# A change to a kernel

A Trainium2 kernel in raw Bass. Each change is traced through the code before it is run; then its result is given, and at the end why.

## The inputs

From the reference program:

~~~python
D_MODEL = 1024
BATCH = 1
SEQ = 256
DEPTH = 2
HEAD_DIM = 64
POOL_WINDOWS = (2, 4, 8, 16)
POOL_GROUPS = 4
POOL_GROUP_DIM = 64
POOL_WIDTH = POOL_GROUPS * POOL_GROUP_DIM
DIFF_HEADS = 4
DIFF_V_DIM = 2 * HEAD_DIM
DIFF_QK_WIDTH = DIFF_HEADS * 2 * HEAD_DIM
DIFF_WIDTH = DIFF_HEADS * DIFF_V_DIM
SB_HEADS = 4
SB_WIDTH = SB_HEADS * HEAD_DIM
FOX_HEADS = 4
FOX_WIDTH = FOX_HEADS * HEAD_DIM
N_BRANCHES = 4
BRANCH_WIDTHS = (POOL_WIDTH, DIFF_WIDTH, SB_WIDTH, FOX_WIDTH)
MIX_WIDTH = POOL_WIDTH + DIFF_WIDTH + SB_WIDTH + FOX_WIDTH
IN_SPLITS = (POOL_WIDTH,
             DIFF_QK_WIDTH, DIFF_QK_WIDTH, DIFF_WIDTH,
             SB_WIDTH, SB_WIDTH, SB_WIDTH,
             FOX_WIDTH, FOX_WIDTH, FOX_WIDTH, FOX_HEADS,
             N_BRANCHES * D_MODEL)
D_IN = sum(IN_SPLITS)
D_FF = -(-(8 * D_MODEL) // (3 * 256)) * 256
Q_BLOCK = 128
ROPE_THETA = 10000.0
NORM_EPS = 1e-6
kernel_name = 'hybrid_gated_parallel_mixers'
_drawn_inputs = setup_inputs
def setup_inputs(seed: int = 0) -> dict:
    key = jax.random.key(seed)
    ks = jax.random.split(key, 22)
    branch_row_scale = jnp.concatenate(
        [jnp.full((w,), w ** -0.5, jnp.float32) for w in BRANCH_WIDTHS])[:, None]
    return {
        'x': _normal(ks[0], (BATCH, SEQ, D_MODEL), 1.0),
        'attn_norm': 1.0 + _normal(ks[1], (DEPTH, D_MODEL), 0.02),
        'ffn_norm': 1.0 + _normal(ks[2], (DEPTH, D_MODEL), 0.02),
        'w_in': _normal(ks[3], (DEPTH, D_MODEL, D_IN), D_MODEL ** -0.5),
        'b_gate': _normal(ks[4], (DEPTH, N_BRANCHES, D_MODEL), 0.1),
        'b_forget': 3.0 + _normal(ks[5], (DEPTH, FOX_HEADS), 0.5),
        'pool_w': _normal(ks[6], (DEPTH, POOL_GROUPS, POOL_GROUP_DIM, POOL_GROUP_DIM), POOL_GROUP_DIM ** -0.5),
        'pool_scale': 1.0 + _normal(ks[7], (DEPTH, POOL_WIDTH), 0.02),
        'diff_q_norm': 1.0 + _normal(ks[8], (DEPTH, HEAD_DIM), 0.02),
        'diff_k_norm': 1.0 + _normal(ks[9], (DEPTH, HEAD_DIM), 0.02),
        'diff_subln': 1.0 + _normal(ks[10], (DEPTH, DIFF_V_DIM), 0.02),
        'lam_q1': _normal(ks[11], (DEPTH, HEAD_DIM), 0.1),
        'lam_k1': _normal(ks[12], (DEPTH, HEAD_DIM), 0.1),
        'lam_q2': _normal(ks[13], (DEPTH, HEAD_DIM), 0.1),
        'lam_k2': _normal(ks[14], (DEPTH, HEAD_DIM), 0.1),
        'fox_q_norm': 1.0 + _normal(ks[15], (DEPTH, HEAD_DIM), 0.02),
        'fox_k_norm': 1.0 + _normal(ks[16], (DEPTH, HEAD_DIM), 0.02),
        'w_branch': _normal(ks[17], (DEPTH, MIX_WIDTH, D_MODEL), 1.0) * branch_row_scale,
        'w_out': _normal(ks[18], (DEPTH, D_MODEL, D_MODEL), D_MODEL ** -0.5),
        'w_ffn_up': _normal(ks[19], (DEPTH, D_MODEL, 2 * D_FF), D_MODEL ** -0.5),
        'w_ffn_down': _normal(ks[20], (DEPTH, D_FF, D_MODEL), D_FF ** -0.5),
    }
def setup_inputs(seed=0):
    import zlib
    import numpy as np
    out = dict(_drawn_inputs(seed))
    spreads = {}
    factors = {'ffn_norm': 3.148,
     'pool_scale': 4.962,
     'diff_q_norm': 5.343,
     'diff_k_norm': 5.142,
     'diff_subln': 5.259,
     'lam_q1': 2.732,
     'lam_q2': 2.81,
     'lam_k2': 2.675,
     'fox_q_norm': 8.0,
     'fox_k_norm': 8.0}
    for name, (base, spread) in spreads.items():
        noise = np.random.default_rng([zlib.crc32(name.encode()), seed]).standard_normal(out[name].shape)
        drawn = base * np.exp(spread * noise) if base else spread * noise
        out[name] = __import__('jax').numpy.asarray(drawn.astype(out[name].dtype))
    for name, factor in factors.items():
        out[name] = (out[name] * factor).astype(out[name].dtype)
    return out
~~~

## The kernel

This version passes the check below. Parts that the changes do not touch are left out, as marked.

~~~python
import math
from contextlib import ExitStack
import numpy as np
import concourse.bass as bass
from concourse import mybir
F32 = mybir.dt.float32
F32R = mybir.dt.float32r
BF16 = mybir.dt.bfloat16
I32 = mybir.dt.int32
ALU = mybir.AluOpType
ACT = mybir.ActivationFunctionType
AX_X = mybir.AxisListType.X
P = 128
TT = 2
SEQ = TT * P
DEPTH = 2
D = 1024
KD = D // P
HD = 64
NC = 512
# ... lines 21 to 25 left out
LINE = 2048
# ... lines 27 to 38 left out
ITEMS += [(("gate", g), "w_in", [(OFF["gate"] + g * NC, NC)], KD) for g in range(8)]
KB = [range(0, 2), range(2, 6), range(6, 8), range(8, 10)]
ITEMS += [(("branch", j, n), "w_branch", [(j * NC, NC)], KB[n]) for j in range(2) for n in range(4)]
ITEMS += [(("out", j), "w_out", [(j * NC, NC)], KD) for j in range(2)]
NPAIR = 5
for _p in range(NPAIR):
    ITEMS += [(("ffg", _p), "w_up", [(_p * NC, NC)], KD), (("ffu", _p), "w_up", [(D_FF + _p * NC, NC)], KD)]
ITEMS += [("fflast", "w_up", [(NPAIR * NC, 256), (D_FF + NPAIR * NC, 256)], KD)]
ITEMS += [(("down", j), "w_down", [(j * NC, NC)], KF) for j in range(2)]
# ... lines 48 to 79 left out
AHEAD = 4
assert (OFF["gate"] + 8 * NC, U) == (7428, 144)
# ... lines 82 to 91 left out
_PE = [(0, "tr_norm", "attn", 0, 1),
# ... lines 93 to 97 left out
_PE += [(50, "tr_diff", 0), (51, "tr_diff", 1),
        (B0 + 8, "tr_merged", 0), (O0 + 2, "tr_merged", 1),
        (F0, "tr_norm", "ffn", 0, 1)]
# ... lines 101 to 106 left out
PE_MID = {0: [("tr_norm", "attn", 1, 0), ("tr_norm", "attn", 1, 1)],
          F0 - 4: [("tr_norm", "ffn", 0, 0)],
          F0: [("tr_norm", "ffn", 1, 0), ("tr_norm", "ffn", 1, 1)]}
PE_NEXT = ("tr_norm", "attn", 0, 0)
QK_BANKS = {"dq": "TO", "dk": "AB"}
def stage_parts(stage, *args):
    if stage == "tr_norm":
        which, t, b = args
        return [((stage, which, t, b), "ABTO"[2 * t + b])]
# ... lines 116 to 143 left out
STAGE_EVENTS = [e for e, _ in stage_parts(*PE_NEXT)]
# ... lines 145 to 148 left out
_SV = [(0, "norm_evac", "attn", 0, 0), (0, "norm_evac", "attn", 0, 1), (0, "squares", "attn", 0), (0, "residual", "down", 1, 1), (0, "gain", "attn", 1, 1),
       (1, "norm_evac", "attn", 1, 0), (1, "norm_evac", "attn", 1, 1), (1, "squares", "attn", 1),
# ... lines 151 to 176 left out
_SV += [(LAST["fflast"] + 1, "ff_gate", NPAIR), (LAST["fflast"] + 1, "ff_up", NPAIR),
        (LAST["fflast"] + 3, "act_evac", NPAIR),
        (U - 3, "residual", "down", 0, 0), (U - 3, "gain", "attn", 0, 0),
        (U - 3, "residual", "down", 0, 1), (U - 3, "gain", "attn", 0, 1),
        (U - 1, "residual", "down", 1, 0), (U - 1, "gain", "attn", 1, 0)]
# ... lines 182 to 184 left out
def evac_events():
    out = []
    for s in _ORDER:
        if s[0] == "norm_evac":
            out += [("norm", *s[1:])]
# ... lines 190 to 231 left out
def build(nc, x, attn_norm, ffn_norm, w_in, b_gate, w_branch, w_out, w_ffn_up, w_ffn_down, consts, params, out):
# ... lines 233 to 239 left out
    with ExitStack() as ctx:
# ... lines 241 to 243 left out
        first_turn = {(*kind, t, b): 2 * b + t + 1 for kind in (("tr_norm", "attn"), ("norm", "attn"))
# ... lines 245 to 251 left out
        def nth(semaphore, layer, event):
            order_in_layer = event_order[id(semaphore)]
            if layer == 0 and event in first_turn:
                return first_turn[event]
            return layer * len(order_in_layer) + order_in_layer[event]
        def sem(name):
            return ctx.enter_context(nc.semaphore(name))
        raw = sb("raw", [P, RAW, 2, NC], align=LINE)
        w_hi = sb("w_hi", [P, RING, 2, NC], F32R, align=LINE)
        w_lo = sb("w_lo", [P, RING, 2, NC], F32R, align=LINE)
        x_sb = sb("x_sb", [P, TT, D])
        hT = [sb("hT_hi", [P, KD, SEQ], F32R, align=LINE), sb("hT_lo", [P, KD, SEQ], F32R, align=LINE)]
# ... lines 264 to 267 left out
        bias = sb("bias", [P, 2, NC])
# ... lines 269 to 279 left out
        gain_column = sb("gain_column", [P, KD])
# ... lines 281 to 284 left out
        y_norm = {"attn": sb("y_attn", [P, TT]), "ffn": sb("y_ffn", [P, TT])}
# ... lines 286 to 320 left out
        def hn(t):
            return wide[:, t, 0:D]
        gain_row = {"ffn": wide[:, 0, D:2 * D], "attn": wide[:, 1, D:2 * D]}
# ... lines 324 to 332 left out
        bulk = ctx.enter_context(nc.psum_tensor("bulk", [P, 2, TT, NC], F32))
        bankAB = ctx.enter_context(nc.psum_tensor("bankAB", [P, 2, NC], F32))
        bankT = ctx.enter_context(nc.psum_tensor("bankT", [P, NC], F32))
        bankO = ctx.enter_context(nc.psum_tensor("bankO", [P, NC], F32))
        bank = {"A": bankAB[:, 0, :], "B": bankAB[:, 1, :], "T": bankT[:, :], "O": bankO[:, :]}
        y_attn, y_ffn = y_norm["attn"], y_norm["ffn"]
# ... lines 339 to 345 left out
        stage_done = signal("stage_done", STAGE_EVENTS)
        evacs = evac_events()
        lhs_hi = signal("lhs_hi", evacs)
# ... lines 349 to 353 left out
        gain_column_ready = sem("gain_column_ready")
        gain_loaded = {"attn": sem("attn_gain_loaded"), "ffn": sem("ffn_gain_loaded")}
# ... lines 356 to 396 left out
        sumsq = {w: signal(f"sumsq_{w}", [(t, j) for t in range(TT) for j in range(2)]) for w in ("attn", "ffn")}
        hn_ready = {w: signal(f"hn_ready_{w}", [(t, j) for t in range(TT) for j in range(2)]) for w in ("attn", "ffn")}
        y_ready = {w: signal(f"y_ready_{w}", ["y"]) for w in ("attn", "ffn")}
# ... lines 400 to 417 left out
        def _(sp):
# ... lines 419 to 433 left out
            def load_x(t, j):
                half = slice(j * NC, (j + 1) * NC)
# ... lines 436 to 445 left out
            for layer in range(DEPTH):
                for u in range(U):
                    if u in BIAS_AT:
# ... lines 449 to 453 left out
                        sp.dma_start(bias[:, g % 2, :], b_gate[layer, g // 2, (g % 2) * NC:(g % 2 + 1) * NC]
                                     .partition_broadcast(P)).then_inc(bias_loaded[g % 2], 16)
                    if u == O0 + 5:
# ... lines 457 to 459 left out
                        if layer + 1 < DEPTH:
                            sp.dma_start(gain_row["attn"], attn_norm[layer + 1].partition_broadcast(P)) \
                                .then_inc(gain_loaded["attn"], 16)
# ... lines 463 to 474 left out
            for t in range(TT):
                for j in range(2):
                    half = slice(j * NC, (j + 1) * NC)
# ... lines 478 to 481 left out
        def _(pool):
# ... lines 483 to 493 left out
            for layer in range(DEPTH):
# ... lines 495 to 534 left out
                for j in range(2):
                    for n in range(1, 4):
                        for t in range(TT):
                            pool.wait_ge(gated, nth(gated, layer, (j, n, t)))
                            m = merged(t)[:, j * NC:(j + 1) * NC]
                            ins = pool.tensor_tensor(m, m, wide[:, t, n * D + j * NC:n * D + (j + 1) * NC], ALU.add)
# ... lines 541 to 546 left out
        def _(act):
# ... lines 548 to 552 left out
            def split_hi(g):
                layer, u = divmod(g, U)
                width = sum(w for _, w in ITEMS[UNITS[u][0]][2])
                loaded[g % RAW] += 16 * len(ITEMS[UNITS[u][0]][2])
                act.wait_ge(raw_loaded[g % RAW], loaded[g % RAW])
                if g >= RING:
                    act.wait_ge(unit_done, nth(unit_done, *divmod(g - RING, U)))
                act.activation(w_hi[:, g % RING, :, 0:width], raw[:, g % RAW, :, 0:width], ACT.Copy).then_inc(hi_ready, 1)
            def lhs_part(layer, event, dst, src, scale=None):
                ins = act.activation(dst, src, ACT.Copy) if scale is None else act.activation(dst, src, ACT.Copy, scale=scale)
                ins.then_inc(lhs_hi, 1)
            def row_squares(layer, which, t):
                for j in range(2):
# ... lines 566 to 571 left out
                    act.activation(scratch(t, 2 + j), x_sb[:, t, j * NC:(j + 1) * NC],
                                   ACT.Square, accum_out=ssq[:, t, j:j + 1]).then_inc(sumsq[which], 1)
            def norm_evac(layer, which, t, b):
                act.wait_ge(stage_done, nth(stage_done, layer, ("tr_norm", which, t, b)))
                lhs_part(layer, ("norm", which, t, b), hT[0][:, 4 * b:4 * b + 4, t * P:(t + 1) * P],
                         bank["ABTO"[2 * t + b]].rearrange("p (k q) -> p k q", k=4))
            def head_squares(layer, which, item, c0, width, copy_to=None):
                for t in range(TT):
                    wait_item(act, layer, item, t)
                    src = item_bank(layer, ITEM_AT[item], t)
                    if copy_to is not None:
                        act.activation(copy_to[:, t, :], src[:, 256 - c0:512 - c0], ACT.Copy, scale=y_attn[:, t:t + 1]) \
                            .then_inc(v_ready, 1)
                    act.activation(scratch(t, SQ, width), src[:, c0:c0 + width], ACT.Square).then_inc(squares, 1)
            def qk_norm(layer, which):
                if which == "dk":
                    act.wait_ge(stage_done, nth(stage_done, layer, ("tr_ss", 1)))
                else:
                    act.wait_ge(sumsq["attn"], nth(sumsq["attn"], layer, (1, 1)))
                head_squares(layer, which, which, 0, 512)
            def fox_forget(layer):
# ... lines 593 to 596 left out
                act.activation(e, a, ACT.Exp, scale=-1.0).then_inc(act_step, 1)
# ... lines 598 to 602 left out
            def qk_evac(layer, which):
                for t in range(TT):
                    act.wait_ge(stage_done, nth(stage_done, layer, ("tr_qk", which, t)))
                    act.activation(
                        qT[which][0][:, :, t * P:(t + 1) * P], bank[QK_BANKS[which][t]].rearrange("p (h q) -> p h q", h=4),
                        ACT.Copy, scale=HD ** -0.5 if which == "dq" else 1.0).then_inc(qkT_hi, 1)
            def pool_evac_a(layer):
                act.wait_ge(stage_done, nth(stage_done, layer, ("pool_a",)))
                act.activation(pooledT, bank["O"], ACT.Copy).then_inc(pooled, 1)
            def pool_evac_b(layer):
                act.wait_ge(stage_done, nth(stage_done, layer, ("pool_b",)))
                for pr in range(2):
                    lhs_part(layer, ("pool", pr), oT[0][:, pr, :], bank["T"][:, pr * SEQ:(pr + 1) * SEQ], psc[:, pr:pr + 1])
            def ss(layer):
                act.wait_ge(y_ready["attn"], nth(y_ready["attn"], layer, "y"))
                for t in range(TT):
                    wait_item(act, layer, "ss", t)
                    src = item_bank(layer, ITEM_AT["ss"], t)
                    act.activation(scratch(t, SQ), src, ACT.Copy, scale=y_attn[:, t:t + 1]).then_inc(ss_staged, 1)
            def ss_evac(layer):
                for t in range(TT):
                    act.wait_ge(stage_done, nth(stage_done, layer, ("tr_ss", t)))
                    src = bank["TO"[t]].rearrange("p (k q) -> p k q", k=4)
                    act.activation(sT[0][:, 0:2, t * P:(t + 1) * P], src[:, 0:2, :], ACT.Copy, scale=HD ** -0.5)
                    act.activation(sT[0][:, 2:4, t * P:(t + 1) * P], src[:, 2:4, :], ACT.Copy).then_inc(sT_hi, 1)
            def dv(layer):
                for t in range(TT):
                    wait_item(act, layer, "dv", t)
                    act.activation(v_d[:, t, :], item_bank(layer, ITEM_AT["dv"], t), ACT.Copy, scale=y_attn[:, t:t + 1]) \
                        .then_inc(v_ready, 1)
            def pf(layer):
                for t in range(TT):
                    act.wait_ge(forget_in, nth(forget_in, layer, t))
                    act.activation(pool_u[t], item_bank(layer, ITEM_AT["pf"], t)[:, 0:256], ACT.Copy,
                                   scale=y_attn[:, t:t + 1]).then_inc(u_ready, 1)
            def sb_logs(layer, pair):
                act.wait_ge(stage_done, nth(stage_done, layer, ("sb_scores", pair)))
                act.activation(sb1[:, :, :], bankAB[:, :, 0:384], ACT.Abs).then_inc(act_step, 1)
                act.wait_ge(act_step, count_step())
                act.activation(sb2[:, :, :], sb1[:, :, :], ACT.Exp, scale=-1.0).then_inc(act_step, 1)
                act.wait_ge(act_step, count_step())
                act.activation(sb1[:, :, :], sb2[:, :, :], ACT.Ln, bias=1.0).then_inc(sb_ln, 1)
            def sb_split(layer, pair):
                act.wait_ge(sb_sp, nth(sb_sp, layer, pair))
                act.activation(softplus[0][:, :, :], sb2[:, :, :], ACT.Copy).then_inc(sb_hi, 1)
            def sb_weights(layer, pair):
                act.wait_ge(stage_done, nth(stage_done, layer, ("sb_sums", pair)))
                act.activation(sb1[:, :, :], bankAB[:, :, 0:384], ACT.Exp).then_inc(sb_w, 1)
            def sb_evac(layer, pair):
                act.wait_ge(stage_done, nth(stage_done, layer, ("sb_out", pair)))
                lhs_part(layer, ("sb", pair), oT[0][:, 6 + pair, :], bank["O"][:, 0:SEQ])
            def svfq(layer):
                act.wait_ge(normed, nth(normed, layer, ("dk", 1)))
                head_squares(layer, "fq", "svfq", 256, 256, v_s)
            def fkfv(layer):
                act.wait_ge(normed, nth(normed, layer, ("fq", 1)))
                head_squares(layer, "fk", "fkfv", 0, 256, v_f)
            def fox_evac(layer, which):
                for t in range(TT):
                    act.wait_ge(stage_done, nth(stage_done, layer, ("tr_fox", which, t)))
                    act.activation(
                        qT[which][0][0:HD + 2, :, t * P:(t + 1) * P], bank["AB"[t]][0:HD + 2, :].rearrange("p (h q) -> p h q", h=4),
                        ACT.Copy).then_inc(qkT_hi, 1)
            def softmax(layer, kind, h):
                act.wait_ge(maxed, nth(maxed, layer, (kind, h)))
                if (kind, h) != jobs[0]:
                    act.wait_ge(probs_ready, nth(probs_ready, layer, jobs[jobs.index((kind, h)) - 1]))
                maps = [("A", 0), ("B", 1)] if kind == "diff" else [("AB"[h % 2], 0)]
                for b, m in maps:
                    act.activation(expd[:, m, 0:256], bank[b][:, 0:256], ACT.Exp, bias=nmx[:, m:m + 1],
                                   accum_out=den[:, m:m + 1])
                    last = act.activation(expd[:, m, 256:384], bank[b][:, 256:384], ACT.Exp, bias=nmx[:, 2 + m:3 + m],
                                          accum_out=den[:, 2 + m:3 + m])
                last.then_inc(exped, 1)
            def probs_evac(layer, kind, h):
                act.wait_ge(stage_done, nth(stage_done, layer, ("tr_probs", kind, h)))
                act.activation(probsT[:, :], bank["T"][:, 0:384], ACT.Copy).then_inc(probsT_ready, 1)
            def pv_evac(layer, kind, h):
                if kind == "fox":
                    act.wait_ge(stage_done, nth(stage_done, layer, ("pv", kind, h)))
                    r = (h % 2) * HD
                    lhs_part(layer, ("fox", h), oT[0][r:r + HD, 8 + h // 2, :], bank["O"][r:r + HD, 0:SEQ])
            def diff_evac(layer, t):
                act.wait_ge(stage_done, nth(stage_done, layer, ("tr_diff", t)))
                lhs_part(layer, ("diff", t), oT[0][:, 2:6, t * P:(t + 1) * P],
                         bank["TO"[t]].rearrange("p (h q) -> p h q", h=4), gsub)
            def sigmoid(layer, n, t):
                act.wait_ge(gate_ready, nth(gate_ready, layer, (2 * n + 1, t)))
                g = wide[:, t, n * D:(n + 1) * D]
                act.activation(g, g, ACT.Sigmoid).then_inc(gate_open, 1)
            def merged_evac(layer, j):
                for t in range(TT):
                    act.wait_ge(stage_done, nth(stage_done, layer, ("tr_merged", j, t)))
                    lhs_part(layer, ("merged", j, t), hT[0][:, 4 * j:4 * j + 4, t * P:(t + 1) * P],
                             bank[("AB", "TO")[j][t]].rearrange("p (k q) -> p k q", k=4))
            def ff_gate(layer, p):
                item, width = (("ffg", p), NC) if p < NPAIR else ("fflast", 256)
                if p == 0:
                    act.wait_ge(y_ready["ffn"], nth(y_ready["ffn"], layer, "y"))
                for t in range(TT):
                    wait_item(act, layer, item, t)
                    if p >= 2:
                        act.wait_ge(ff_ready, nth(ff_ready, layer, (p - 2, t)))
                    act.activation(ff_tmp(t, p, width), item_bank(layer, ITEM_AT[item], t)[:, 0:width],
                                   ACT.Sigmoid, scale=y_ffn[:, t:t + 1]).then_inc(ff_sig, 1)
            def act_evac(layer, p):
                blocks = 4 if p < NPAIR else 2
                for t in range(TT):
                    act.wait_ge(stage_done, nth(stage_done, layer, ("tr_act", p, t)))
                    lhs_part(layer, ("act", p, t), aT[0][:, 4 * p:4 * p + blocks, t * P:(t + 1) * P],
                             bank[("AB", "TO")[p % 2][t]][:, 0:blocks * P].rearrange("p (k q) -> p k q", k=blocks))
            def nothing(*_):
                pass
            stages = dict(residual=nothing, gain=nothing, squares=row_squares, norm_ffn=nothing, norm_evac=norm_evac,
                          qk_norm=qk_norm, lambda_sums=lambda_sums, lambdas=nothing, pf=pf, sb_split=sb_split, maxima=nothing,
                          fox_forget=fox_forget, qk_evac=qk_evac, cum_evac=nothing, pool_evac_a=pool_evac_a,
                          pool_evac_b=pool_evac_b, ss=ss, ss_evac=ss_evac, sb_logs=sb_logs, svfq=svfq,
                          sb_weights=sb_weights, sb_evac=sb_evac, fox_evac=fox_evac, fkfv=fkfv, dv=dv,
# ... lines 721 to 739 stand in the diff
                    if g < 2 and stage in ("norm_evac", "gain"):
                        continue
                    stages[stage](layer, *args)
                if u == 2:
                    act.preload_act_table_set("natural_log_exp_and_others")
                if g + AHEAD < DEPTH * U:
                    split_hi(g + AHEAD)
        @block.vector
        def _(vec):
            steps = [0]
            def count_step():
                steps[0] += 1
                return steps[0]
            def split_lo(g):
                layer, u = divmod(g, U)
                width = sum(w for _, w in ITEMS[UNITS[u][0]][2])
                vec.wait_ge(hi_ready, nth(hi_ready, layer, u))
                vec.tensor_tensor(w_lo[:, g % RING, :, 0:width], raw[:, g % RAW, :, 0:width],
                                  w_hi[:, g % RING, :, 0:width].bitcast(F32), ALU.subtract).then_inc(lo_ready, 1)
            def lhs_rest(layer, event, dst, src, high, scale=None):
                vec.wait_ge(lhs_hi, nth(lhs_hi, layer, event))
                if scale is None:
                    ins = vec.tensor_tensor(dst, src, high.bitcast(F32), ALU.subtract)
                else:
                    ins = vec.scalar_tensor_tensor(out=dst, in0=src, scalar=scale, in1=high.bitcast(F32),
                                                   op0=ALU.mult, op1=ALU.subtract)
                ins.then_inc(lhs_lo, 1)
            m_, h_, y_, a_ = (stat[:, 20 * i:20 * i + 20] for i in range(4))
            def rsqrt(n):
                m, h, y, a = m_[:, 0:n], h_[:, 0:n], y_[:, 0:n], a_[:, 0:n]
                vec.tensor_scalar(h, m, -0.5, None, ALU.mult)
                vec.tensor_scalar(y.bitcast(I32), m.bitcast(I32), -0.5, RSQRT_MAGIC, ALU.mult, ALU.add).then_inc(vec_step, 1)
                vec.wait_ge(vec_step, count_step())
                for _ in range(3):
                    vec.tensor_tensor(a, y, y, ALU.mult).then_inc(vec_step, 1)
                    vec.wait_ge(vec_step, count_step())
                    vec.tensor_tensor(a, a, h, ALU.mult).then_inc(vec_step, 1)
                    vec.wait_ge(vec_step, count_step())
                    vec.scalar_tensor_tensor(out=y, in0=a, scalar=1.5, in1=y, op0=ALU.add, op1=ALU.mult) \
                        .then_inc(vec_step, 1)
                    vec.wait_ge(vec_step, count_step())
            def mean_square(which, layer, n):
                vec.wait_ge(sumsq[which], nth(sumsq[which], layer, (1, 1)))
                vec.tensor_tensor(m_[:, n:n + TT], ssq[:, :, 0], ssq[:, :, 1], ALU.add).then_inc(vec_step, 1)
                vec.wait_ge(vec_step, count_step())
                vec.tensor_scalar(m_[:, n:n + TT], m_[:, n:n + TT], 1.0 / D, EPS, ALU.mult, ALU.add).then_inc(vec_step, 1)
                vec.wait_ge(vec_step, count_step())
            def residual(layer, which, t, j):
                if layer < 0:
                    return
                wait_item(vec, layer, (which, j), t)
                xs = x_sb[:, t, j * NC:(j + 1) * NC]
                vec.tensor_tensor(xs, item_bank(layer, ITEM_AT[(which, j)], t), xs, ALU.add) \
                    .then_inc(x_out if which == "out" else x_down, 1)
            def gain(layer, which, t, j):
                if layer == DEPTH:
                    return
                half = slice(j * NC, (j + 1) * NC)
                if which == "ffn":
                    vec.wait_ge(x_out, nth(x_out, layer, (t, j)))
                else:
                    vec.wait_ge(x_down, nth(x_down, layer - 1, (t, j)))
                vec.wait_ge(gain_loaded[which], 16 * (layer + (which == "ffn")))
                vec.tensor_tensor(hn(t)[:, half], x_sb[:, t, half], gain_row[which][:, half], ALU.mult) \
                    .then_inc(hn_ready[which], 1)
            def norm_ffn(layer):
                mean_square("ffn", layer, 0)
                rsqrt(TT)
                vec.tensor_copy(y_ffn[:, :], y_[:, 0:TT]).then_inc(y_ready["ffn"], 1)
                vec.wait_ge(y_ready["ffn"], nth(y_ready["ffn"], layer, "y"))
            def norm_evac(layer, which, t, b):
                lhs_rest(layer, ("norm", which, t, b), hT[1][:, 4 * b:4 * b + 4, t * P:(t + 1) * P],
                         bank["ABTO"[2 * t + b]].rearrange("p (k q) -> p k q", k=4),
                         hT[0][:, 4 * b:4 * b + 4, t * P:(t + 1) * P])
            def head_norm(layer, which, item, c0, heads):
                width, n = heads * HD, TT * heads
                if which == "dq":
                    mean_square("attn", layer, n)
                    vec.tensor_scalar(eps_heads[:, :], m_[:, n:n + TT], EPS, None, ALU.mult)
                for t in range(TT):
# ... lines 820 to 835 left out
                if which == "dq":
                    vec.tensor_copy(y_attn[:, :], y_[:, n:n + TT]).then_inc(y_ready["attn"], 1)
                    vec.wait_ge(y_ready["attn"], nth(y_ready["attn"], layer, "y"))
# ... lines 839 to 867 left out
            def cum_evac(layer):
                vec.wait_ge(stage_done, nth(stage_done, layer, ("cum",)))
# ... lines 870 to 872 left out
            def pool_evac_b(layer):
                vec.wait_ge(lhs_hi, nth(lhs_hi, layer, ("pool", 1)))
# ... lines 875 to 918 left out
            def maxima(layer, kind, h):
                vec.wait_ge(stage_done, nth(stage_done, layer, ("scores", kind, h)))
# ... lines 921 to 932 left out
            def softmax(layer, kind, h):
                vec.wait_ge(exped, nth(exped, layer, (kind, h)))
                if (kind, h) != jobs[0]:
                    before = jobs[jobs.index((kind, h)) - 1]
                    vec.wait_ge(stage_done, nth(stage_done, layer, ("tr_probs", *before)))
# ... lines 938 to 957 left out
            def pv_evac(layer, kind, h):
                if kind == "diff":
                    vec.wait_ge(stage_done, nth(stage_done, layer, ("pv", kind, h)))
                    vec.tensor_copy(o_d[:, :, h, :], bank["O"][:, 0:SEQ].rearrange("p (t d) -> p t d", t=TT)) \
                        .then_inc(o_d_ready, 1)
                else:
                    r = (h % 2) * HD
                    lhs_rest(layer, ("fox", h), oT[1][r:r + HD, 8 + h // 2, :], bank["O"][r:r + HD, 0:SEQ],
                             oT[0][r:r + HD, 8 + h // 2, :])
            def diff_norm(layer):
                vec.wait_ge(o_sq, nth(o_sq, layer, "squares"))
                for t in range(TT):
                    ins = vec.reduce_sum(m_[:, 4 * t:4 * t + 4], scratch(t, TB).rearrange("p (h d) -> p h d", h=4), AX_X)
                ins.then_inc(vec_step, 1)
                vec.wait_ge(vec_step, count_step())
                vec.tensor_scalar(m_[:, 0:8], m_[:, 0:8], 1.0 / P, EPS, ALU.mult, ALU.add).then_inc(vec_step, 1)
                vec.wait_ge(vec_step, count_step())
                rsqrt(8)
                for t in range(TT):
                    last = vec.tensor_tensor(o_d[:, t, :, :], o_d[:, t, :, :],
                                             y_[:, 4 * t:4 * t + 4].unsqueeze(2).broadcast_to([P, 4, P]), ALU.mult)
                last.then_inc(o_normed, 1)
            def diff_evac(layer, t):
                lhs_rest(layer, ("diff", t), oT[1][:, 2:6, t * P:(t + 1) * P],
                         bank["TO"[t]].rearrange("p (h q) -> p h q", h=4), oT[0][:, 2:6, t * P:(t + 1) * P], gsub)
            def gate(layer, g):
                if g == 1:
                    vec.wait_ge(rotated, nth(rotated, layer, ("fk", 1)))
                for t in range(TT):
                    wait_item(vec, layer, ("gate", g), t)
                    vec.wait_ge(bias_loaded[g % 2], 16 * (4 * layer + g // 2 + 1))
                    vec.scalar_tensor_tensor(out=wide[:, t, g * NC:(g + 1) * NC], in0=item_bank(layer, ITEM_AT[("gate", g)], t),
                                             scalar=y_attn[:, t:t + 1], in1=bias[:, g % 2, :], op0=ALU.mult,
                                             op1=ALU.add).then_inc(gate_ready, 1)
            def branch(layer, j, n):
                for t in range(TT):
                    wait_item(vec, layer, ("branch", j, n), t)
                    vec.wait_ge(gate_open, nth(gate_open, layer, (n, t)))
                    g = wide[:, t, n * D + j * NC:n * D + (j + 1) * NC]
                    vec.tensor_tensor(g, item_bank(layer, ITEM_AT[("branch", j, n)], t), g, ALU.mult).then_inc(gated, 1)
            def merged_evac(layer, j):
                for t in range(TT):
                    lhs_rest(layer, ("merged", j, t), hT[1][:, 4 * j:4 * j + 4, t * P:(t + 1) * P],
                             bank[("AB", "TO")[j][t]].rearrange("p (k q) -> p k q", k=4),
                             hT[0][:, 4 * j:4 * j + 4, t * P:(t + 1) * P])
            def ff_gate(layer, p):
                item, width = (("ffg", p), NC) if p < NPAIR else ("fflast", 256)
                for t in range(TT):
                    vec.wait_ge(ff_sig, nth(ff_sig, layer, (p, t)))
                    s = ff_tmp(t, p, width)
                    vec.scalar_tensor_tensor(out=s, in0=item_bank(layer, ITEM_AT[item], t)[:, 0:width], scalar=y_ffn[:, t:t + 1],
                                             in1=s, op0=ALU.mult, op1=ALU.mult).then_inc(ff_gated, 1)
            def ff_up(layer, p):
                item, c0, width = (("ffu", p), 0, NC) if p < NPAIR else ("fflast", 256, 256)
                for t in range(TT):
                    wait_item(vec, layer, item, t)
                    vec.wait_ge(ff_gated, nth(ff_gated, layer, (p, t)))
                    if p >= 2:
                        vec.wait_ge(stage_done, nth(stage_done, layer, ("tr_act", p - 2, t)))
                    vec.scalar_tensor_tensor(out=ff_act(t, p, width), in0=item_bank(layer, ITEM_AT[item], t)[:, c0:c0 + width],
                                             scalar=y_ffn[:, t:t + 1], in1=ff_tmp(t, p, width), op0=ALU.mult,
                                             op1=ALU.mult).then_inc(ff_ready, 1)
            def act_evac(layer, p):
                blocks = 4 if p < NPAIR else 2
                for t in range(TT):
                    dst = slice(4 * p, 4 * p + blocks)
                    lhs_rest(layer, ("act", p, t), aT[1][:, dst, t * P:(t + 1) * P],
                             bank[("AB", "TO")[p % 2][t]][:, 0:blocks * P].rearrange("p (k q) -> p k q", k=blocks),
                             aT[0][:, dst, t * P:(t + 1) * P])
            def nothing(*_):
                pass
            stages = dict(residual=residual, gain=gain, squares=nothing, norm_ffn=norm_ffn, norm_evac=norm_evac,
                          qk_norm=qk_norm, lambda_sums=lambda_sums, lambdas=lambdas, pf=pf_items, sb_split=sb_split, maxima=maxima,
                          fox_forget=fox_forget, qk_evac=qk_evac, cum_evac=cum_evac, pool_evac_a=nothing,
                          pool_evac_b=pool_evac_b, ss=nothing, ss_evac=ss_evac, sb_logs=sb_logs, svfq=svfq,
                          sb_weights=nothing, sb_evac=sb_evac, fox_evac=fox_evac, fkfv=fkfv, dv=nothing,
                          softmax=softmax, probs_evac=nothing, pv_evac=pv_evac, diff_norm=diff_norm,
                          diff_evac=diff_evac, gate=gate, sigmoid=nothing, branch=branch,
                          merged_evac=merged_evac, ff_gate=ff_gate, ff_up=ff_up, act_evac=act_evac)
            vec.memset(warm[:, :], 0.0).then_inc(warm_ready, 1)
# ... lines 1038 to 1061 stand in the diff
                split_lo(g)
            for g in range(DEPTH * U):
                layer, u = divmod(g, U)
                if g == FIRST["dk"]:
                    vec.wait_ge(consts_loaded, 16)
                    for i, name in enumerate(("ident", "causal", "strict_neg")):
                        vec.tensor_copy(masks[:, i, :], c(name))
                    for i, name in enumerate(("minus_from", "minus_ones")):
                        last = vec.tensor_copy(sums[:, i, :], c(name))
                    last.then_inc(masks_ready, 1)
                for stage, *args in SV_TIMETABLE.get(u, ()):
                    if g < 2 and stage in ("norm_evac", "gain"):
                        continue
                    ahead = stage == "gain" and args[0] == "attn" and u > F0
                    behind = stage == "residual" and args[0] == "down" and u == 0
                    stages[stage](layer + ahead - behind, *args)
                if g + AHEAD < DEPTH * U:
                    split_lo(g + AHEAD)
            residual(DEPTH - 1, "down", 1, 1)
        @block.tensor
        def _(pe):
            identity = c("ident")
            last_read = {b: None for b in "ABTO"}
            def take(banks, *freed):
                for b in banks:
                    if last_read[b] is not None:
                        sig, layer, event = last_read[b]
                        pe.wait_ge(sig, nth(sig, layer, event))
                    last_read[b] = freed
            def product(dst, a, b, start, stop):
                pe.matmul(dst, a[0], b[0], start=start, stop=False, skip_group_check=True)
                pe.matmul(dst, a[0], b[1], start=False, stop=False, skip_group_check=True)
                return pe.matmul(dst, a[1], b[0], start=False, stop=stop, skip_group_check=True)
            def product_pair(halves, start, stop):
                for a_part, b_part in ((0, 0), (0, 1), (1, 0)):
                    for dst, a, b in halves:
                        ins = pe.matmul(dst, a[a_part], b[b_part], start=start and a_part + b_part == 0,
                                        stop=stop and a_part == 1, skip_group_check=True)
                return ins
            def tr_norm(layer, which, t, b):
                pe.wait_ge(hn_ready[which], nth(hn_ready[which], layer, (t, b)))
                name = "ABTO"[2 * t + b]
                take(name, lhs_lo, layer, ("norm", which, t, b))
                for k in range(4):
                    ins = pe.transpose(bank[name][:, k * P:(k + 1) * P], hn(t)[:, (4 * b + k) * P:(4 * b + k + 1) * P], identity)
                ins.then_inc(stage_done, 1)
            def tr_qk(layer, which):
                for t in range(TT):
                    pe.wait_ge(rotated, nth(rotated, layer, (which, t)))
                    name = QK_BANKS[which][t]
                    take(name, qkT_ready, layer, (which, t))
                    for k in range(4):
                        ins = pe.transpose(bank[name][:, k * P:(k + 1) * P], xn(which, t)[:, k * P:(k + 1) * P], identity)
                    ins.then_inc(stage_done, 1)
            def tr_fox(layer, which):
                pe.wait_ge(forget_out, nth(forget_out, layer, "aug"))
                for t in range(TT):
                    pe.wait_ge(rotated, nth(rotated, layer, (which, t)))
                    take("AB"[t], qkT_ready, layer, (which, t))
                    for h in range(4):
                        ins = pe.transpose(bank["AB"[t]][0:HD + 2, h * P:(h + 1) * P], aug[which][:, t, h, :], identity)
                    ins.then_inc(stage_done, 1)
            def tr_ss(layer):
                for t in range(TT):
                    pe.wait_ge(ss_staged, nth(ss_staged, layer, t))
                    take("TO"[t], sT_ready, layer, t)
                    for k in range(4):
                        ins = pe.transpose(bank["TO"[t]][:, k * P:(k + 1) * P], scratch(t, SQ)[:, k * P:(k + 1) * P], identity)
                    ins.then_inc(stage_done, 1)
            def cum(layer):
                pe.wait_ge(forget_out, nth(forget_out, layer, "softplus"))
                take("T", forget_out, layer, "aug")
                sp = fg[:, 4, :]
                pe.matmul(bank["T"][:, 0:8], c("minus_upto"), sp, start=True, stop=False, skip_group_check=True)
                ins = pe.matmul(bank["T"][:, 4:8], c("minus_ones"), sp[:, 0:4], start=False, stop=True, skip_group_check=True)
                ins.then_inc(stage_done, 1)
            def pool_a(layer):
                for t in range(TT):
                    pe.wait_ge(u_ready, nth(u_ready, layer, t))
                pe.wait_ge(bands_loaded, 16)
# ... lines 1142 to 1148 left out
                ins.then_inc(stage_done, 1)
            def pool_b(layer):
# ... lines 1151 to 1155 left out
                ins.then_inc(stage_done, 1)
            def sb_scores(layer, pair):
# ... lines 1158 to 1165 left out
                ins.then_inc(stage_done, 1)
            def sb_sums(layer, pair):
# ... lines 1168 to 1179 left out
                ins.then_inc(stage_done, 1)
            def sb_out(layer, pair):
# ... lines 1182 to 1190 left out
                ins.then_inc(stage_done, 1)
            def scores(layer, kind, h):
# ... lines 1193 to 1214 left out
                ins.then_inc(stage_done, 1)
            def tr_probs(layer, kind, h):
# ... lines 1217 to 1220 left out
                ins.then_inc(stage_done, 1)
            def pv(layer, kind, h):
# ... lines 1223 to 1239 left out
                ins.then_inc(stage_done, 1)
            def tr_diff(layer, t):
# ... lines 1242 to 1245 left out
                ins.then_inc(stage_done, 1)
            def tr_merged(layer, j):
                for t in range(TT):
# ... lines 1249 to 1253 left out
                    ins.then_inc(stage_done, 1)
            def tr_act(layer, p):
                blocks = 4 if p < NPAIR else 2
                for t in range(TT):
# ... lines 1258 to 1262 left out
                    ins.then_inc(stage_done, 1)
            stages = dict(tr_norm=tr_norm, tr_qk=tr_qk, tr_fox=tr_fox, tr_ss=tr_ss, cum=cum, pool_a=pool_a, pool_b=pool_b,
                          sb_scores=sb_scores, sb_sums=sb_sums, sb_out=sb_out, scores=scores, tr_probs=tr_probs, pv=pv,
                          tr_diff=tr_diff, tr_merged=tr_merged, tr_act=tr_act)
            def lhs_of(name, k, t):
# ... lines 1268 to 1273 left out
                if kind == "out":
                    return hT, ("merged", k // 4, t)
                which = "ffn" if kind in ("ffg", "ffu", "fflast") else "attn"
                return hT, ("norm", which, t, k // 4)
            reached = {"high": 0, "low": 0}
            def wait_high(layer, event):
                if nth(lhs_hi, layer, event) > reached["high"]:
                    reached["high"] = nth(lhs_hi, layer, event)
                    pe.wait_ge(lhs_hi, nth(lhs_hi, layer, event))
# ... lines 1283 to 1318 left out
            def turn_x(t, b):
                name = "ABTO"[2 * t + b]
                pe.wait_ge(x_loaded[t][b], 16)
                if name == "O":
                    pe.wait_ge(gain_column_ready, 1)
                take(name, lhs_lo, 0, ("norm", "attn", t, b))
                for k in range(4):
                    ins = pe.transpose(bank[name][:, k * P:(k + 1) * P], x_sb[:, t, (4 * b + k) * P:(4 * b + k + 1) * P], identity)
                ins.then_inc(stage_done, 1)
            def first_products(u, t, a_part, b_part):
                event = ("norm", "attn", t, (2 * u) // 4)
# ... lines 1330 to 1334 left out
                for k in range(2 * u, 2 * u + 2):
                    ins = pe.matmul(dst, hT[a_part][:, k, t * P:(t + 1) * P], (w_hi, w_lo)[b_part][:, u, k % 2, :],
# ... lines 1337 to 1371 left out
            for layer in range(DEPTH):
                u = 0 if layer else GROUPS[0]
                while u < U:
# ... lines 1375 to 1382 left out
                    else:
# ... lines 1384 to 1392 left out
                        if u == U - 4 and layer + 1 < DEPTH:
                            tr_norm(layer + 1, *PE_NEXT[1:])
# ... lines 1395 to 1429 left out
~~~

## The check

Each version is built for the chip and then run in the instruction-level simulator with its race detector on. The run must end, and the outputs must be finite and agree with the reference within bounds. A version can fail by a data race, a semaphore race, a deadlock, NaN or inf, wrong values, a read of memory that it has not written, or a refusal by the build. The simulator fills memory that was never written with NaN and refuses most reads of bytes that still belong to an earlier tile. The race detector takes semaphore waits and drains, with what follows from them, as order. Queue order serves between TensorE's matmuls and transposes, except in the row-tile case below; on another engine it does not order a compute instruction's write after an earlier compute instruction's read, whatever the distance. It also counts as data races, when nothing orders them, two engines on one PSUM bank and 32-partition quadrant, reads included; two matmuls from different row tiles of one tiling mode into one bank and quadrant; and two Pool instructions in which different Q7 cores both read or both write the same 16 partitions, the cores being counted from each operand's start partition. A wait on an engine's compute instruction covers its earlier compute instructions. Most reads of SBUF or PSUM bytes last written under another tensor's name are refused, padding included.

## Change 1, to the kernel above

~~~diff
--- before.py
+++ after.py
@@ -721,19 +721,24 @@
                           softmax=softmax, probs_evac=probs_evac, pv_evac=pv_evac, diff_norm=nothing,
                           diff_evac=diff_evac, gate=nothing, sigmoid=sigmoid, branch=nothing,
                           merged_evac=merged_evac, ff_gate=ff_gate, ff_up=nothing, act_evac=act_evac)
-            def first_hi(t, b):
-                act.wait_ge(hn_ready["attn"], 2 * b + t + 1)
-                lhs_part(0, ("norm", "attn", t, b), hT[0][:, 4 * b:4 * b + 4, t * P:(t + 1) * P],
-                         hn(t)[:, b * NC:(b + 1) * NC].rearrange("p (k q) -> p k q", k=4))
+            def first_gain(t, b):
+                act.wait_ge(stage_done, nth(stage_done, 0, ("tr_norm", "attn", t, b)))
+                act.wait_ge(gain_column_ready, 1)
+                for k in range(4 * b, 4 * b + 4):
+                    q = k - 4 * b
+                    ins = act.activation(hn(t)[:, k * P:(k + 1) * P], bank["ABTO"[2 * t + b]][:, q * P:(q + 1) * P],
+                                         ACT.Copy, scale=gain_column[:, k:k + 1])
+                ins.then_inc(hn_ready["attn"], 1)
             act.dma_start(con[:, 0:P], consts[:, 0:P]).then_inc(identity_loaded, 16)
             act.dma_start(gain_rows[:, :], attn_norm[0].rearrange("(k p) -> k p", p=P)).then_inc(gain_rows_loaded, 16)
             split_hi(0)
-            for t in range(TT):
-                first_hi(t, 0)
-            for g in range(1, AHEAD):
+            first_gain(0, 0)
+            split_hi(1)
+            first_gain(1, 0)
+            for g in range(2, AHEAD):
                 split_hi(g)
             for t in range(TT):
-                first_hi(t, 1)
+                first_gain(t, 1)
             for g in range(DEPTH * U):
                 layer, u = divmod(g, U)
                 for stage, *args in SV_TIMETABLE.get(u, ()):
@@ -1038,24 +1043,25 @@
             vec.wait_ge(gain_rows_turned, 1)
             vec.tensor_copy(gain_column[:, :], bank["O"][:, 0:KD]).then_inc(gain_column_ready, 1)
             vec.wait_ge(gain_column_ready, 1)
-            def first_gain(t, b):
+            def first_hi(t, b):
                 vec.wait_ge(stage_done, nth(stage_done, 0, ("tr_norm", "attn", t, b)))
-                vec.tensor_tensor(hn(t)[:, b * NC:(b + 1) * NC].rearrange("p (k q) -> p k q", k=4),
+                vec.tensor_tensor(hT[0][:, 4 * b:4 * b + 4, t * P:(t + 1) * P],
                                   bank["ABTO"[2 * t + b]].rearrange("p (k q) -> p k q", k=4),
                                   gain_column[:, 4 * b:4 * b + 4].unsqueeze(2).broadcast_to([P, 4, P]),
-                                  ALU.mult).then_inc(hn_ready["attn"], 1)
+                                  ALU.mult).then_inc(lhs_hi, 1)
             def first_lo(t, b):
+                vec.wait_ge(hn_ready["attn"], 2 * b + t + 1)
                 lhs_rest(0, ("norm", "attn", t, b), hT[1][:, 4 * b:4 * b + 4, t * P:(t + 1) * P],
                          hn(t)[:, b * NC:(b + 1) * NC].rearrange("p (k q) -> p k q", k=4),
                          hT[0][:, 4 * b:4 * b + 4, t * P:(t + 1) * P])
-            first_gain(0, 0)
-            first_gain(1, 0)
+            first_hi(0, 0)
+            first_hi(1, 0)
             first_lo(0, 0)
             split_lo(0)
             first_lo(1, 0)
             split_lo(1)
-            first_gain(0, 1)
-            first_gain(1, 1)
+            first_hi(0, 1)
+            first_hi(1, 1)
             first_lo(0, 1)
             first_lo(1, 1)
             for g in range(2, AHEAD):
~~~

### Trace

1. The hunks.
- Hunk 1a (ScalarE): `first_hi` is replaced by `first_gain`. It waits on `stage_done` and `gain_column_ready`, reads `bank["ABTO"[2*t+b]]` in four 128-column activations with `scale=gain_column[:, k:k+1]`, writes `hn(t)`, and increments `hn_ready["attn"]` once. ScalarE's four early `lhs_hi` increments go, and so does its wait on `hn_ready["attn"]`.
- Hunk 1b (ScalarE): the order becomes `split_hi(0)`, gain(0,0), `split_hi(1)`, gain(1,0), `split_hi(2)`, `split_hi(3)`, gain(0,1), gain(1,1).
- Hunk 2a (VectorE): `first_gain` becomes `first_hi`. It reads the same bank, writes `hT[0]` (F32R) in place of `hn(t)`, and increments `lhs_hi` in place of `hn_ready["attn"]`.
- Hunk 2b (VectorE): `first_lo` gains a wait `hn_ready["attn"] >= 2*b+t+1`.
- Hunk 2c (VectorE): the calls are renamed, in the same order.

2. Banks and values. `first_turn` gives 2b+t+1, and the bank is `"ABTO"[2t+b]`.
- (t,b)=(0,0): bank A, value 1.
- (1,0): bank T, value 2.
- (0,1): bank B, value 3.
- (1,1): bank O, value 4.

`turn_x` fills each bank with four transposes, all 128 partitions and 512 columns, and ends with `ins.then_inc(stage_done, 1)`. The calls of `turn_x` are left out; the wait values are those of the mapping above.

3. Who read the bank before the change? Only VectorE: its `first_gain` and, in bank O, its copy to `gain_column`. ScalarE's `first_hi` read `hn(t)` in SBUF after `hn_ready["attn"]`, and `first_lo` read `hn(t)` and `hT[0]`, both SBUF. Each bank had one PSUM reader in the prologue.

4. Who reads bank A after the change? Two engines.
- ScalarE: `act.wait_ge(stage_done, 1)`, `act.wait_ge(gain_column_ready, 1)`, then activations on columns 0:128, 128:256, 256:384 and 384:512 of A, partitions 0 to 127.
- VectorE: `vec.wait_ge(gain_column_ready, 1)` before the definitions, `vec.wait_ge(stage_done, 1)`, then one `tensor_tensor` over all 512 columns of A, partitions 0 to 127.

All four quadrants of bank A are shared.

5. Does any wait order the two reads? First direction, ScalarE before VectorE. VectorE's waits before `first_hi(0, 0)` are `gain_rows_turned`, `gain_column_ready` and `stage_done >= 1`. The new wait on `hn_ready["attn"]` sits in `first_lo`, which is issued after `first_hi(0, 0)` and `first_hi(1, 0)`. `stage_done = 1` comes from the transpose that writes A, and ScalarE's read itself waits for that value, so it cannot follow from that read. This direction is open.

Second direction, VectorE before ScalarE. ScalarE's waits before `first_gain(0, 0)` are `raw_loaded[0]` in `split_hi(0)` (g=0 is below RING, so `unit_done` is skipped), `stage_done >= 1` and `gain_column_ready >= 1`. The last comes from `vec.tensor_copy(gain_column[:, :], bank["O"][:, 0:KD])`, which stands before `first_hi(0, 0)` on VectorE. It covers that copy and earlier instructions only. ScalarE has no wait on `lhs_hi` or `lhs_lo` here. This direction is open as well.

The Trainium skill, "PSUM — Partial Sum Buffer", states that two different engines on one bank and quadrant collide, a ScalarE read with a VectorE read included, whatever the columns, and that the hardware does not arbitrate. The check counts this as a data race, reads included. The pair on bank A is unordered on every schedule: a data race.

6. The other trips.
- (1,0), bank T: VectorE's `first_hi(1, 0)` waits `stage_done >= 2` and comes before any `hn_ready` wait. ScalarE's gain(1,0) adds only the `raw_loaded` wait of `split_hi(1)` and its own `stage_done >= 2`. Unordered again.
- (0,1), bank B: VectorE has by then waited `hn_ready["attn"] >= 2` and `hi_ready` for g=0 and 1. Those cover ScalarE up to gain(1,0), not gain(0,1), which gives value 3. No order.
- (1,1), bank O: `first_hi(1, 1)` is issued before `first_lo(0, 1)` waits for 3. Value 4 is waited for only in `first_lo(1, 1)`. The fourth bank races like the rest.

7. Bank O against the gain column. ScalarE's read of O follows `gain_column_ready >= 1`, hence VectorE's copy out of `bank["O"][:, 0:KD]`. `turn_x` waits for the same value before it overwrites O. Nothing new here.

8. Semaphore counts. `hn_ready["attn"]` gets four increments in layer 0 from ScalarE, in the order (0,0), (1,0), (0,1), (1,1), matching 1 to 4 in `first_lo`. Each increment is on the last of four activations, and a wait on it covers the earlier three. `lhs_hi` gets 1 to 4 from VectorE in the same order. ScalarE's later `lhs_hi` increments come after `norm_evac` is skipped at g<2, in stages behind `stage_done` waits; the timetable and TensorE lines that tie them to VectorE's four are partly left out. Inside the prologue each semaphore has a single incrementing engine, so no wait there can be met by two sources.

9. Deadlock? VectorE's `first_lo(0, 0)` needs `hn_ready = 1`; ScalarE's gain(0,0) needs `raw_loaded`, `stage_done = 1` and `gain_column_ready`, all available without `first_lo`. `split_lo(0)` needs `hi_ready = 1`, given first. `first_lo(1, 0)` needs gain(1,0), behind `split_hi(1)`, a DMA wait. `split_lo(1)` needs `hi_ready = 2`, given before gain(1,0). gain(0,1) stands behind `split_hi(2)` and `split_hi(3)`, as the old `first_hi(t, 1)` did, and now waits for `stage_done = 3` directly. The refill of `raw` and the TensorE prologue order are left out. The printed lines show no cycle.

10. SBUF order. `first_lo` reads `hn(t)` after ScalarE's write through the new `hn_ready` wait. It reads `hT[0]` after VectorE's own write through `vec.wait_ge(lhs_hi, ...)` in `lhs_rest`. Bank reuse goes through `take(name, lhs_lo, 0, ...)`, and the `lhs_lo` increment follows both `hn_ready` and `lhs_hi`, so both readers are done before TensorE rewrites the bank.

11. Operands. ScalarE reads PSUM and writes SBUF, with a [128,1] F32 pointer scale, written by the copy it waits for; the form equals `scale=y_attn[:, t:t + 1]`. k runs 0 to 7, inside `gain_column` of KD=8 columns, and `hn` columns reach 1024. VectorE's `first_hi` has one PSUM input and one SBUF input, shapes [128,4,128] on all three operands. Its F32R output matches the F32R `hT[1]` output of `lhs_rest` with a PSUM source in `norm_evac`. On F32R outputs of VectorE the Trainium skill does not say more. No allocation grows.

12. Values. hi is the F32R form of bank times gain, and lo is `hn` minus hi, with `hn` the same product from ScalarE. The sum hi+lo equals `hn`, so the arithmetic would agree with the reference.

13. Forecast. No printed line points to a build refusal or a cycle. The unordered ScalarE and VectorE reads of bank A in steps 4 and 5 hold on every schedule and occur in the prologue, before anything else could fail; banks T, B and O repeat them. The version is expected to fail with a data race, a PSUM bank conflict between two readers.

Verdict before the run: it fails with a data race (chance of passing: 4 in 100).

### Result

The version failed with a data race.

~~~text
PsumBankConflict: PSUM bank conflict (core 0): Activation READ(bankAB) and the earlier DVE READ(bankAB) both use PSUM bank 4, partitions 0-31, and nothing orders them: the earlier instruction is DVE instruction #3 and engine Activation is only synchronized with DVE instructions through #2.
Prior Instruction I-2282 : DVE TensorTensor wait:S[stage_done]>=1 out=[dt.float32r@hT_hi_set:[[2048, 128], [256, 4], [1, 128]]] in=[dt.float32@bankAB_set:[[1024, 128], [1, 512]], dt.float32@gain_column_set:[[8, 128], [1, 4], [0, 128]]] op=AluOpType.mult  update:S[lhs_hi]++1
Current Instruction I-850 : ACT Activation wait:S[gain_column_ready]>=1 out=[dt.float32@wide_set:[[8192, 128], [1, 128]]] in=[dt.float32@bankAB_set:[[1024, 128], [1, 128]], 0, dt.float32@gain_column_set:[[8, 128], [1, 1]], 0] func=ActivationFunctionType.Copy 
~~~

## Trying a fix

Steps 4 and 5, repeated in step 6, found this: I-2282 is `first_hi(0, 0)`, DVE instruction #3; I-850 opens `first_gain(0, 0)`, synchronized only through #2, the `gain_column` copy. PSUM bank 4 is A. Each ScalarE read needs VectorE's matching `lhs_hi` increment first.

~~~diff
--- before.py
+++ after.py
@@ -723,5 +723,5 @@
                           merged_evac=merged_evac, ff_gate=ff_gate, ff_up=nothing, act_evac=act_evac)
             def first_gain(t, b):
-                act.wait_ge(stage_done, nth(stage_done, 0, ("tr_norm", "attn", t, b)))
+                act.wait_ge(lhs_hi, nth(lhs_hi, 0, ("norm", "attn", t, b)))
                 act.wait_ge(gain_column_ready, 1)
                 for k in range(4 * b, 4 * b + 4):
~~~

The waits for 1 to 4 on `lhs_hi` put each ScalarE read after VectorE's read of the same bank, and through VectorE's wait after the transposes. No cycle shows: `first_hi(0, 1)` needs only `hn_ready` 2 and `hi_ready` 2, both given earlier. The wait for 4 also orders ScalarE's later `lhs_hi` increments after VectorE's four. Left-out `hT` or `wide` users could still hide a race, a small risk. Chance of passing: 86 in 100.

The patched version passed the check.

The run confirms that the version with the four `lhs_hi` waits passes; the patched version was not run on a chip. The try's account of `first_hi(0, 1)` was short: that call also waits for `stage_done >= 3`, from a `turn_x` call that is left out, so the run and not the printed lines shows that no cycle arises there. The patch cures the fault and keeps both engines in their new roles. It gives up the overlap of ScalarE's and VectorE's reads within a bank. Moving the `hn_ready["attn"]` wait from `first_lo` to `first_hi` would order the same pairs the other way; that is untried.

## Why change 1 failed

The rule comes from the check and from the Trainium skill, "PSUM — Partial Sum Buffer": two engines may not use one bank and quadrant unordered, reads included.

The original prologue had ScalarE read `hn(t)` in SBUF, so VectorE alone read the bank.

A chip would be harmed whenever the reads overlap: that page reports status 1004 and mostly wrong data for colliding readers (not run).

The trace in hindsight. The trace's forecast was right, and step 5 decided it.

Step 2 took its wait values without the left-out `turn_x` calls; the message confirms `stage_done >= 1` for bank A. Steps 8 and 9 left the later `lhs_hi` order and the TensorE prologue open, and step 11 left the F32R output open. The patched version keeps VectorE's `first_hi` and its increments and ran clean in the simulator. The repeats on banks T, B and O in step 6 were not shown by a run, since the message stops at A; the patched version orders them with the same wait.

To carry over. When a change gives a PSUM bank and quadrant a second engine, reader or writer, look for a wait, direct or through other waits, that puts one engine's access after the other's. A wait that two readers share on the TensorE write orders neither against the other.
